# A change to a kernel

A Trainium2 kernel in Tile. Each change is traced through the code before it is run; then its result is given, and at the end why.

## The inputs

From the reference program:

~~~python
D_MODEL = 1024
BATCH = 1
SEQ = 512
DEPTH = 1
PLE_DIM = 256
MIX_WIDTH = D_MODEL
ATTN_WIDTH = MIX_WIDTH // 2
CONV_WIDTH = MIX_WIDTH - ATTN_WIDTH
V_DIM = 64
NOPE_DIM = 64
ROPE_DIM = 32
N_ATTN_HEADS = ATTN_WIDTH // V_DIM
Q_RANK = D_MODEL // 4
KV_RANK = D_MODEL // 4
N_CONV_GROUPS = 8
CONV_K = 3
IN_COLS = Q_RANK + KV_RANK + ROPE_DIM + 3 * CONV_WIDTH
D_FF = ((8 * D_MODEL // 3 + 255) // 256) * 256
ROPE_THETA = 10000.0
Q_BLOCK = 128
EPS = 1e-6
DEPTH_2 = 2
CHUNK = 64
N_MIXERS = 2
RET_HEADS = 4
RET_DK = D_MODEL // RET_HEADS
RET_DV = 2 * RET_DK
RET_QK = RET_HEADS * RET_DK
RET_VW = RET_HEADS * RET_DV
ROPE_BASE = 10000.0
ATT_HEADS = 16
ATT_DH = D_MODEL // ATT_HEADS
PAST_CHUNKS = 8
BAND_PAST = PAST_CHUNKS * CHUNK
BAND = (PAST_CHUNKS + 1) * CHUNK
MAX_REL = 256
REL_TABLE = MAX_REL + CHUNK
D_FF_2 = 4 * D_MODEL
_drawn_inputs = setup_inputs
def setup_inputs(seed=0):
    out = dict(first_inputs(seed))
    for name, value in second_inputs(seed + 1).items():
        if name != "x":
            out[name + "_2"] = value
    return out
def setup_inputs(seed=0):
    import zlib
    import numpy as np
    out = dict(_drawn_inputs(seed))
    spreads = {}
    factors = {'ple_norm': 3.065,
     'mix_norm_g_2': 4.024,
     'ret_gn_g_2': 8.0,
     'att_rel_bias_2': 8.0,
     'mlp_norm_g_2': 3.259}
    for name, (base, spread) in spreads.items():
        noise = np.random.default_rng([zlib.crc32(name.encode()), seed]).standard_normal(out[name].shape)
        drawn = base * np.exp(spread * noise) if base else spread * noise
        out[name] = __import__('jax').numpy.asarray(drawn.astype(out[name].dtype))
    for name, factor in factors.items():
        out[name] = (out[name] * factor).astype(out[name].dtype)
    return out
~~~

## The kernel

This version passes the check below. Parts that the changes do not touch are left out, as marked.

~~~python
from contextlib import ExitStack
import concourse.bass as bass
import concourse.tile as tile
from concourse import mybir
from concourse._compat import with_exitstack
F32 = mybir.dt.float32
F32R = mybir.dt.float32r
I32 = mybir.dt.int32
AF = mybir.ActivationFunctionType
ALU = mybir.AluOpType
AX = mybir.AxisListType
P = 128
T = 512
NT = T // P
D = 1024
KT = D // P
EPS = 1e-6
HW = 80
N_E = (19, 11)
W_OUT = (8, 2, 2, 13, 13)
DOWN = (12, 1, 3, 10, 12)
HC = 100
HE = 60
HT = 30
PER = (14, 10, 6)
OUT = (6, 6)
LAT = (6, 6, 12, 6, 5, 8, 2)
HID = (0, 9)
N_RET = (8, 5)
N_MLP = ((9, 8), (14, 6))
N_CH = (14, 12)
GG = (6, 7, 6)
FIN = (5, 8)
CO = (4, 11)
IDLE = 8
PER2 = (10,) * 8 + (13, 10, 9) + (10,) * 5 + (3,)
BIG = 1.0e30
MAGIC = 12582912.0
INV2PI = (0.15911865234375, 3.628432750701904e-05, 6.4192136051133275e-09, 1.4246381851990009e-12)
GAINS = [
    ("mix_pre", 8), ("q_norm", 2), ("kv_norm", 2), ("conv_w", 12), ("attn_gn", 4), ("conv_gn", 4),
    ("mix_post", 8), ("ffn_pre", 8), ("ffn_post", 8), ("ple", 8), ("mix0", 8), ("mix1", 8),
    ("ret_gn", 16), ("mlp0", 8), ("mlp1", 8), ("final", 8),
]
GOFF = {}
_n = 0
for _name, _cnt in GAINS:
    GOFF[_name] = _n
    _n += _cnt
NGAIN = _n
@with_exitstack
def kernel_body(
    ctx: ExitStack,
    tc: tile.TileContext,
    xT, pT, pos, gains, ident_c, trig_c, causal_c, rope_c, decay_c, strips,
    w_lat, w_in, w_uqk, w_uv, w_oa, w_oc, w_gu, w_gate, w_up, w_down, w_ple_proj, w_pg, w_ple_gate,
    r_qkg, r_v, r_out, a_qk, a_v, a_out, m_w1, m_w2,
    outT,
):
    nc = tc.nc
    act, dve, pe, sp = nc.scalar, nc.vector, nc.tensor, nc.sync
    const = ctx.enter_context(tc.tile_pool(name="const", bufs=1))
    wpool = ctx.enter_context(tc.tile_pool(name="wpool", bufs=3))
    ppool = ctx.enter_context(tc.tile_pool(name="ppool", bufs=22))
    tpool = ctx.enter_context(tc.tile_pool(name="tpool", bufs=8))
    spool = ctx.enter_context(tc.tile_pool(name="spool", bufs=2))
    dpool = ctx.enter_context(tc.tile_pool(name="dpool", bufs=1, space=bass.MemoryType.DRAM))
    psum = ctx.enter_context(tc.tile_pool(name="psum", bufs=8, space=bass.MemoryType.PSUM))
    ctx.enter_context(tc.manual_schedule(engines={mybir.EngineType.PE}))
    def pair():
        return ppool.tile([P, 2, T], F32R, tag="p", name="pair")
    def tmp(dt=F32):
        return tpool.tile([P, T], dt, tag="t", name="tmp")
    def bank(n=T):
        return psum.tile([P, n], F32, tag="b", name="bank")
    def small(n=NT, dt=F32, tag="sm"):
        return spool.tile([P, n], dt, tag=tag, name="small", bufs=12 if tag == "sm" else 4)
    def f32(ap):
        return ap.bitcast(F32)
    def g_(name, i):
        c = GOFF[name] + i
        return gn[:, c:c + 1]
    def mul(out, a, b):
        dve.tensor_tensor(out=out, in0=a, in1=b, op=ALU.mult)
    def add(out, a, b):
        dve.tensor_tensor(out=out, in0=a, in1=b, op=ALU.add)
    def sub(out, a, b):
        dve.tensor_tensor(out=out, in0=a, in1=b, op=ALU.subtract)
    def copy(out, a):
        act.activation(out, a, AF.Copy)
    def split(dst, src, rows=slice(0, P)):
        copy(dst[rows, 0, :], src[rows, :])
        sub(dst[rows, 1, :], src[rows, :], f32(dst[rows, 0, :]))
    def split_gain(src, gain, dst=None, tok=slice(0, T)):
        dst = pair() if dst is None else dst
        act.activation(dst[:, 0, tok], src[:, tok], AF.Copy, scale=gain)
        dve.scalar_tensor_tensor(out=dst[:, 1, tok], in0=src[:, tok], scalar=gain, in1=f32(dst[:, 0, tok]),
                                 op0=ALU.mult, op1=ALU.subtract)
        return dst
    def apply_norm(dst, src, gain, r):
        dve.scalar_tensor_tensor(out=dst, in0=src, scalar=gain, in1=r, op0=ALU.mult, op1=ALU.mult)
    def weight_tiles(pool=None):
        raw = wpool.tile([P, 8 * P], F32, tag="wr", name="wr")
        return [raw] + [(pool or wpool).tile([P, 8 * P], F32R, tag=t, name=t) for t in ("wh", "wl")]
    def load_weights(t, src, c):
        raw, hi, lo = t
        sp.dma_start(raw[:, c], src[:, c])
        with tc.high_priority(offset=HW):
            copy(hi[:, c], raw[:, c])
            sub(lo[:, c], raw[:, c], f32(hi[:, c]))
    def weights(src, n=8 * P):
        t = weight_tiles()
        load_weights(t, src, slice(0, n))
        return t[1:]
    def rows(src, mt, k0=0, nk=8):
        return src[mt * P:(mt + 1) * P, k0 * P:(k0 + nk) * P]
    def mm3(out, ah, al, bh, bl, start, stop):
        pe.matmul(out, lhsT=ah, rhs=bh, start=start, stop=False)
        pe.matmul(out, lhsT=al, rhs=bh, start=False, stop=False)
        pe.matmul(out, lhsT=ah, rhs=bl, start=False, stop=stop)
    ALL = slice(0, T)
    HALVES = (slice(0, T // 2), slice(T // 2, T))
    def units(out, w, cols, acts, start=True, stop=True, tok=ALL):
        hi, lo = w
        n = len(acts)
        for i, (c, a) in enumerate(zip(cols, acts)):
            mm3(out[:, tok], hi[:, c:c + P], lo[:, c:c + P], a[:, 0, tok], a[:, 1, tok],
                start and i == 0, stop and i == n - 1)
            if i < n - 1:
                yield
# ... lines 131 to 150 left out
            w = loaded[kk]
            for k in range(2):
                a = acts[2 * kk + k]
                for m in range(4):
                    c = slice(k * T + m * P, k * T + (m + 1) * P)
                    mm3(outs[m][:, tok], w[0][:, c], w[1][:, c], a[:, 0, tok], a[:, 1, tok],
                        kk + k == 0, kk == KT // 2 - 1 and k == 1)
                    yield
    def units_tok(outs, src, r0, acts):
        nk = len(acts)
        for kk in range(nk // 2):
            w = weights(src[(r0 + kk) * P:(r0 + kk + 1) * P, :])
            for t in range(NT):
                ts = slice(t * P, (t + 1) * P)
                for k in range(2):
                    a = acts[2 * kk + k]
                    c = slice(k * T, (k + 1) * T)
                    mm3(outs[t], a[:, 0, ts], a[:, 1, ts], w[0][:, c], w[1][:, c],
                        kk + k == 0, 2 * kk + k == nk - 1)
                    if 2 * kk + k < nk - 1 or t < NT - 1:
                        yield
    def pull(gen, n):
        for _ in range(n):
            next(gen, None)
    def drain(gen):
        for _ in gen:
            pass
    K8 = [k * P for k in range(KT)]
    class Norm:
        def __init__(self, n, t0=0, nt=NT, acc=None):
            self.n, self.nt = n, nt
            self.tok = slice(t0 * P, (t0 + nt) * P)
            self.acc, self.r, self.col = acc, None, None
            self.eps = acc is not None
            self.waiting = []
        def square(self, src):
            w = self.nt * P
            if self.acc is None:
                self.acc = tmp()[:, :w]
                act.activation(self.acc, src, AF.Square)
            else:
                t = tmp()[:, :w]
                act.activation(t, src, AF.Square)
                if self.eps:
                    add(self.acc, self.acc, t)
                else:
                    dve.scalar_tensor_tensor(out=self.acc, in0=self.acc, scalar=self.n * EPS / P, in1=t,
                                             op0=ALU.add, op1=ALU.add)
                    self.eps = True
        def column(self):
            ps = bank()
            for t in range(self.nt):
                ts = slice(t * P, (t + 1) * P)
                pe.transpose(ps[:, ts], self.acc[:, ts], ident)
            with tc.high_priority(offset=HC):
                self.root(ps)
        def root(self, ps):
            s, u, y, z, w = (small(dt=d, tag=g)[:, :self.nt] for d, g in
                             ((F32, "sm"), (F32, "sm"), (I32, "smi"), (F32, "sm"), (F32, "sm")))
            stt, n = dve.scalar_tensor_tensor, self.n
# ... lines 211 to 220 left out
            stt(out=w, in0=u, scalar=5.0, in1=z, op0=ALU.add, op1=ALU.mult)
            self.col = w
        def spread(self, sbuf=True):
            ps = bank()[:, :self.nt * P]
            for t in range(self.nt):
                pe.transpose(ps[:, t * P:(t + 1) * P], self.col[:, t:t + 1].to_broadcast([P, P]), ident)
            self.r = ps
            if sbuf:
                self.r = spool.tile([P, T], F32, tag="rb", name="rb", bufs=3)
                with tc.high_priority(offset=HC):
                    copy(self.r, ps)
            for f in self.waiting:
                f()
        def then(self, f):
            if self.r is None:
                self.waiting.append(f)
            else:
                f()
        def run(self, gen, a=10, b=8):
            pull(gen, a)
            self.column()
            pull(gen, b)
            self.spread()
    class SplitNorm:
        def __init__(self, n):
            self.whole = Norm(n)
        def square(self, src):
            self.whole.square(src)
        def fold(self):
            acc = self.whole.acc
            self.halves = [Norm(self.whole.n, t, 2, acc[:, t * P:(t + 2) * P]) for t in (0, 2)]
    class Head:
        def __init__(self, qp, kp, rws, strip, scale, vps, c, done, on_act=False, stacked=0):
            self.on_act, self.stacked = on_act, stacked
            self.qp, self.kp, self.rws, self.strip, self.scale = qp, kp, rws, strip, scale
            self.vps, self.c, self.done = vps, c, done
            self.mx, self.sm, self.rs = small(), small(), small()
            self.s = {}
            self.pt = None
        def scores(self, i):
# ... lines 261 to 271 left out
            dve.tensor_tensor_reduce(out=s[:, :n], in0=ps[:, :n], in1=self.strip[:, T - n:T], scale=-self.scale,
                                     scalar=3.0e38, op0=ALU.add, op1=ALU.min, accum_out=self.mx[:, col])
            act.activation(s[:, :n], s[:, :n], AF.Exp, bias=self.mx[:, col], scale=-1.0,
                           accum_out=self.sm[:, col])
            dve.reciprocal(self.rs[:, col], self.sm[:, col])
            if self.on_act:
                act.activation(s[:, :n], s[:, :n], AF.Copy, scale=self.rs[:, col])
            else:
                dve.tensor_scalar(s[:, :n], s[:, :n], self.rs[:, col], None, ALU.mult)
        def turn(self, i, ptp):
            if self.pt is None:
                self.pt = [ptp.tile([P, 13 * P], F32R, tag=f"pt{e}", name="pt") for e in range(2)]
# ... lines 284 to 293 left out
        def pv(self):
            po = bank()
            for j in range(NT):
                v = self.vps[j][:, self.c:self.c + P]
                ks = slice(4 * j * P, (3 * j + NT) * P)
                both = (po[:, j * P:], v, self.pt[0][:, ks])
                one = (po[:64, j * P:], v[:, :64], self.pt[1][:, ks])
                for o, a, b in (both, one) if j < NT - 1 else (one, both):
                    pe.matmul(o, lhsT=a, rhs=b, start=j == 0 and a is v, stop=j == NT - 1 and a is v)
            self.done(po)
    def join(dst, po):
        t = tmp()
        copy(t[:64, :], po[64:, :])
        add(dst, po[:64, :], t[:64, :])
    def value_tile(pool, ps, col=None):
        if pool is None:
            v = pair().rearrange("p e t -> p (e t)")
        else:
            v = pool.tile([P, 2 * T], F32R, tag="v", name="v", bufs=4)
        v4 = v.rearrange("p (h e d) -> p h e d", e=2, d=64)
        s3 = ps.rearrange("p (h d) -> p h d", d=64)
        if col is None:
            copy(v4[:, :, 0, :], s3)
            sub(v4[:, :, 1, :], s3, f32(v4[:, :, 0, :]))
        else:
            act.activation(v4[:, :, 0, :], s3, AF.Copy, scale=col)
            dve.scalar_tensor_tensor(out=v4[:, :, 1, :], in0=s3, scalar=col, in1=f32(v4[:, :, 0, :]),
                                     op0=ALU.mult, op1=ALU.subtract)
        return v
    def attention(n, head, fill, per, ptp, last, ahead=lambda h: None):
        prev = None
        for h in range(n + 1):
# ... lines 326 to 333 left out
                prev.pv()
            if cur:
                pull(fill, 1)
                cur.scores(1)
                cur.scores(0)
                if h + 1 < n:
                    ahead(h + 1)
                pull(fill, per(h) - 5)
                cur.turn(3, ptp)
                pull(fill, 1)
                cur.turn(2, ptp)
                pull(fill, 1)
                cur.turn(1, ptp)
                cur.turn(0, ptp)
            prev = cur
    gn = const.tile([P, NGAIN], F32, name="gn", tag="gn")
    xs = []
    for kt in range(KT):
        t = const.tile([P, T], F32, name=f"x{kt}", tag=f"x{kt}")
        xs.append(t)
    act.dma_start(gn, gains)
    act.dma_start(xs[0], xT[:P, :])
    warm = small(1)
    dve.memset(warm, 0.0)
    copy(warm, warm)
    idle = wpool.tile([P, 8 * P], F32R, tag="wl", name="idle")
    dve.memset(f32(idle[:, :T]), 0.0)
    zero = bank()
    for _ in range(IDLE):
        pe.matmul(zero, lhsT=idle[:, :P], rhs=idle[:, :T], start=True, stop=True)
    ident = const.tile([P, P], F32, name="ident", tag="ident")
    pp, es, n_e, es_t = [], [], Norm(D), []
    def embed_load():
        for k in range(2):
            pr = pair()
            raw = tmp()
            act.dma_start(raw, pT[k * P:(k + 1) * P, :])
            split(pr, raw)
            pp.append(pr)
    def embed(n):
        for mt in range(len(es), len(es) + n):
            if mt % 2 == 0:
                w = weights(w_ple_proj[(mt // 4) * P:(mt // 4 + 1) * P, mt % 4 * 2 * P:(mt % 4 + 2) * 2 * P], 4 * P)
            ps = bank()
            yield from units(ps, w, K8[:2] if mt % 2 == 0 else K8[2:4], pp)
            y = f32(es_t[mt // 2][:, mt % 2, :])
            with tc.high_priority(offset=HE):
                copy(y, ps)
            es.append(y)
            if mt >= 6:
                n_e.square(y)
            yield
    ys, ys_t, mixed = [], [], []
    n_post = SplitNorm(D)
    with tc.tile_pool(name="m1", bufs=1) as m1, tc.tile_pool(name="pt1", bufs=1) as ptp:
        tcst = m1.tile([P, 1], F32, name="tcst", tag="tcst")
        posi = m1.tile([P, 64], I32, name="posi", tag="posi")
        causal = m1.tile([P, T], F32, name="causal", tag="causal")
        n_x = Norm(D)
        hn = []
        def first_in(kt):
            if kt > 0:
                sp.dma_start(xs[kt], xT[kt * P:(kt + 1) * P, :])
            if kt == 3:
                sp.dma_start(tcst, trig_c)
                sp.dma_start(posi, pos)
                sp.dma_start(ident, ident_c)
            if kt == KT - 1:
                sp.dma_start(causal, causal_c)
            return split_gain(xs[kt], g_("mix_pre", kt))
        lat_ps = [bank() for _ in range(4)]
        drain(units4(lat_ps, w_lat, hn, first_in))
        for kt in range(KT):
            n_x.square(xs[kt])
        trig = m1.tile([P, T], F32, name="trig", tag="trig")
        def angles():
            posf, ang, k_, fr, acc, al = (m1.tile([P, 64], F32, name=f"a{i}", tag=f"a{i}") for i in range(6))
            ah = m1.tile([P, 64], F32R, name="ah", tag="ah")
            sc = m1.tile([P, 3, 64], F32, name="sc", tag="sc")
# ... lines 413 to 426 left out
            for i, off in enumerate((0.25, 0.5, 0.0)):
# ... lines 428 to 430 left out
                sub(sc[:, i, :], fr, k_)
            act.activation(sc, sc, AF.Sin, scale=6.2831850)
            hbm = dpool.tile([8, 16, 3, 64], F32, name="hbm", tag="hbm")
            nc.gpsimd.dma_start(hbm.rearrange("b f i n -> (b f) i n"), sc)
# ... lines 435 to 439 left out
        keys = [[pair(), pair()] for _ in range(2)]
        krs, conv, late, vps = [], [], [], []
        n_conv = Norm(512)
        def rotated_keys(i):
            for e, rw in enumerate((slice(64, 128), slice(0, 64))):
                split(keys[i][e], krs[0], rw)
        def first_fill():
            w = weights(rows(w_in, 0))
            ps = bank()
            yield from units(ps, w, K8, hn)
            def key_rope(ps=ps):
                z, z2 = tmp(), tmp()
                kr = m1.tile([P, T], F32, name="kr", tag="kr")
                mul(z, ps, n_x.r)
                mul(z, z, trig)
                copy(z2[0:32, :], z[32:64, :])
                add(kr[0:32, :], z[0:32, :], z2[0:32, :])
                for r0 in (32, 64, 96):
                    copy(kr[r0:r0 + 32, :], kr[0:32, :])
                krs.append(kr)
                rotated_keys(0)
            late.append(key_rope)
            yield
            for c in range(4):
                zz = []
                for part in (1, 2, 0):
                    w = weights(rows(w_in, 1 + 4 * part + c))
                    ps = bank()
                    yield from units(ps, w, K8, hn)
                    def gate(ps=ps, part=part, c=c, zz=zz):
                        if part == 1:
                            zz.append(tmp())
                            copy(zz[0], ps)
                        elif part == 2:
                            u = zz[0]
                            mul(u, ps, u)
                            mul(u, u, r_sq)
                            y = m1.tile([P, T], F32, name=f"conv{c}", tag=f"conv{c}")
                            conv.append(y)
                            dve.tensor_scalar(y, u, g_("conv_w", c), None, ALU.mult)
                            for k in (1, 2):
                                dve.scalar_tensor_tensor(out=y[:, k:], in0=u[:, :T - k],
                                                         scalar=g_("conv_w", 4 * k + c), in1=y[:, k:],
                                                         op0=ALU.mult, op1=ALU.add)
                        else:
                            y = conv[c]
                            mul(y, ps, y)
                            mul(y, y, n_x.r)
                            n_conv.square(y)
                    if vps:
                        gate()
                    else:
                        late.append(gate)
                    yield
        fill = first_fill()
        lat = {}
        n_lat = [Norm(256), Norm(256)]
        zs = []
        def latents():
            for m in range(4):
                z = tmp()
                mul(z, lat_ps[m], n_x.r)
                n_lat[m // 2].square(z)
                zs.append(z)
        n_x.then(latents)
        n_x.run(fill, *LAT[:2])
        pull(fill, LAT[2])
        n_lat[0].column()
        n_lat[1].column()
        pull(fill, LAT[3])
        for i in (1, 0):
            n_lat[i].spread()
            nm = ("q_norm", "kv_norm")[i]
            lat[nm] = []
            for j in range(2):
                t = tmp()
                apply_norm(t, zs[2 * i + j], g_(nm, j), n_lat[i].r)
                pr = pair()
                split(pr, t)
                lat[nm].append(pr)
        r_sq = m1.tile([P, T], F32, name="r_sq", tag="r_sq")
# ... lines 521 to 523 left out
        att = [m1.tile([P, T], F32, name=f"att{i}", tag=f"att{i}") for i in range(4)]
# ... lines 525 to 527 left out
        def project(h):
            if h == 2:
                rotated_keys(1)
            if h % 2 == 0:
                wq[0] = weights(w_uqk[(h // 2) * P:(h // 2 + 1) * P, :], 6 * P)
                ps = bank()
                yield from units(ps, wq[0], K8[:2], lat["kv_norm"])
                for e in range(2):
                    rw = slice(64 * e, 64 * e + 64)
                    k = keys[h // 2 % 2][e]
                    copy(k[rw, 0, :], ps[rw, :])
                    sub(k[rw, 1, :], ps[rw, :], f32(k[rw, 0, :]))
                yield
            ps = bank()
            yield from units(ps, wq[0], K8[2:4] if h % 2 == 0 else K8[4:6], lat["q_norm"])
            raw = tmp()
            nope, turned = (slice(0, 64), slice(64, 128))[::1 if h % 2 == 0 else -1]
            copy(raw[nope, :], ps[nope, :])
            mul(raw[turned, :], ps[turned, :], trig[turned, :])
            qs[h] = pair()
            split(qs[h], raw)
            yield
        def conv_out():
            for mt in range(KT):
                if mt % 2 == 0:
                    w = weights(rows(w_oc, mt // 2))
                    ys_t.append(pair())
                ps = bank()
                yield from units(ps, w, K8[mt % 2 * 4:mt % 2 * 4 + 4], mixed)
                ys.append(f32(ys_t[-1][:, mt % 2, :]))
                n_conv.then(lambda y=ys[-1], ps=ps: mul(y, ps, n_conv.r))
                yield
        def mixer_fill():
            for h in range(1, 7):
                yield from project(h)
                if h == 6:
                    embed_load()
                for _ in range(left * h // 6 - left * (h - 1) // 6):
                    next(fill, None)
                    yield
            yield from fill
            es_t.append(pair())
            for c in range(4):
                mixed.append(split_gain(conv[c], g_("conv_gn", c)))
            yield from project(7)
            yield from embed(2)
            co = conv_out()
            for _ in range(CO[0]):
                next(co)
                yield
            n_conv.column()
            for _ in range(CO[1]):
                next(co)
                yield
            n_conv.spread()
            yield from co
        def mla_head(h):
            def done(po):
                join(att[h // 2][64 * (h % 2):64 * (h % 2) + 64, :], po)
                if h % 2:
                    n_att.square(att[h // 2])
            return Head(qs.pop(h), keys[h // 2 % 2][h % 2], slice(0, P), causal, 96 ** -0.5, vps, h * P, done, True)
        first = project(0)
        pull(first, 2)
        banks = [bank() for _ in range(NT)]
        values = units_tok(banks, w_uv, 0, lat["kv_norm"])
        pull(values, LAT[6])
        drain(first)
        drain(values)
        vps += [value_tile(None, ps) for ps in banks]
        for f in late:
            f()
        pull(fill, LAT[5])
        left = 13 * KT - sum(LAT[:6])
        mf = mixer_fill()
        per = [left * (h + 1) // 6 - left * h // 6 + 2 + h % 2 * 2 for h in range(6)]
        attention(8, mla_head, mf, lambda h: per[h] if h < 6 else PER[h - 6], ptp, PER[2])
        pull(mf, OUT[0])
        n_att.column()
        drain(mf)
        heads = []
        for i in range(4):
            heads.append(split_gain(att[i], g_("attn_gn", i)))
        def out_unit(mt, ps, w, tok):
            yield from units(ps, w, K8[mt % 2 * 4:mt % 2 * 4 + 4], heads, tok=tok)
            def evacuate():
                y, t = ys[mt][:, tok], tmp()[:, tok]
                mul(t, ps[:, tok], n_att.r[:, tok])
                add(y, y, t)
                (n_post if tok == ALL else n_post.halves[HALVES.index(tok)]).square(y)
            n_att.then(evacuate)
            yield
        def att_out():
            for mt in range(5):
                if mt % 2 == 0:
                    w = weights(rows(w_oa, mt // 2))
                yield from out_unit(mt, bank(), w, ALL)
            ws = [w] + [weights(rows(w_oa, 3))] * 2
            ps3 = [bank() for _ in ws]
            n_post.fold()
            for tok in HALVES:
                for k in range(3):
                    yield from out_unit(5 + k, ps3[k], ws[k], tok)
        out = att_out()
        pull(out, OUT[1])
        n_att.spread()
        pull(out, 32 + W_OUT[0] - OUT[1])
        n_post.halves[0].column()
        drain(out)
    ff = tc.tile_pool(name="ff", bufs=3, reuse_waits="tile")
    ffp = ff.__enter__()
    def post_norm_add(norm, ys, gname, nxt):
        tok = norm.tok
        for mt in range(KT):
            t = tmp()
            apply_norm(t[:, tok], ys[mt][:, tok], g_(gname, mt), norm.r)
            add(xs[mt][:, tok], xs[mt][:, tok], t[:, tok])
            nxt(mt, tok)
    def boundary(norm, ys, gname, nxt, fill, counts, src, acts, loaded):
# ... lines 647 to 657 left out
        post_norm_add(b, ys, gname, nxt)
        drain(first)
        drain(fill)
        return banks, units4(banks, src, acts, loaded=loaded, tok=b.tok)
    es_t += [pair(), pair()]
    hn = [pair() for _ in range(KT)]
    def ffn_in(mt, tok):
        split_gain(xs[mt], g_("ffn_pre", mt), hn[mt], tok)
    w4 = load4(w_gu, 1, pool=ffp)
    banks, rest = boundary(n_post, ys, "mix_post", ffn_in, embed(4), W_OUT, w_gu, hn, w4)
    n_x = Norm(D)
    for mt in range(KT):
        n_x.square(xs[mt])
    drain(rest)
    accs = []
    n_post = SplitNorm(D)
    for y in es:
        n_e.square(y)
    def hidden(hid, pg, pu):
        tg, tu = tmp(), tmp()
        mul(tg, pg, n_x.r)
        act.activation(tg, tg, AF.Silu)
        mul(tu, pu, n_x.r)
        mul(tu, tu, tg)
        pr = pair()
        split(pr, tu)
        hid.append(pr)
    def hidden_group(hid, tiles):
        for i in tiles:
            ps = []
            for src in (w_gate, w_up):
                w = weights(rows(src, i))
                ps.append(bank())
                yield from units(ps[-1], w, K8, hn)
                if src is w_up:
                    n_x.then(lambda ps=ps: hidden(hid, *ps))
                yield
    h0 = 0
    for nh in (8, 8, 6):
        hid = []
        if h0 == 0:
            for i in range(2):
                n_x.then(lambda i=i: hidden(hid, banks[i], banks[2 + i]))
            gen = hidden_group(hid, range(2, nh))
            n_x.run(gen, *HID)
            drain(gen)
        else:
            drain(hidden_group(hid, range(h0, h0 + nh)))
        last = h0 + nh == 22
        for mt in range(KT - 3 if last else KT):
            w = weights(rows(w_down, mt, h0, nh), nh * P)
            ps = bank()
            drain(units(ps, w, K8[:nh], hid))
            if h0 == 0:
                y = ffp.tile([P, T], F32, name=f"f{mt}", tag=f"f{mt}", bufs=1)
# ... lines 713 to 718 left out
        if last:
            ws = [weights(rows(w_down, mt, h0, nh), nh * P) for mt in range(KT - 3, KT)]
            ps3 = [bank() for _ in ws]
            n_post.fold()
            def down_last(norm):
                tok = norm.tok
                for mt in range(KT - 3, KT):
                    w, ps = ws[mt - KT + 3], ps3[mt - KT + 3]
                    yield from units(ps, w, K8[:nh], hid, tok=tok)
                    add(accs[mt][:, tok], accs[mt][:, tok], ps[:, tok])
                    norm.square(accs[mt][:, tok])
                    yield
            drain(down_last(n_post.halves[0]))
            second = down_last(n_post.halves[1])
            pull(second, DOWN[0])
            n_post.halves[0].column()
            drain(second)
        h0 += nh
    es_t.append(pair())
    hx = [pair() for _ in range(KT)]
    def ple_in(mt, tok):
        copy(hx[mt][:, 0, tok], xs[mt][:, tok])
        sub(hx[mt][:, 1, tok], xs[mt][:, tok], f32(hx[mt][:, 0, tok]))
    w4 = load4(w_pg, 1, pool=ffp)
    banks, rest = boundary(n_post, accs, "ffn_post", ple_in, embed(2), DOWN, w_pg, hx, w4)
    def embed_add(ps, mt):
        t = tmp()
        act.activation(t, ps, AF.Sigmoid)
        mul(t, t, es[mt])
        add(xs[mt], xs[mt], t)
    class Next:
        def __init__(self, gname):
            self.gname, self.norm, self.hn = gname, Norm(D), [None] * KT
        def take(self, mt):
            self.hn[mt] = split_gain(xs[mt], g_(self.gname, mt))
            self.norm.square(xs[mt])
    nx = Next("mix0")
    n_e.run(rest, *N_E)
    for mt in range(KT):
        apply_norm(es[mt], es[mt], g_("ple", mt), n_e.r)
    drain(rest)
    for mt in range(KT):
        if mt >= 4:
            w = weights(rows(w_ple_gate, mt - 4))
            banks.append(bank())
            drain(units(banks[mt], w, K8, hx))
        embed_add(banks[mt], mt)
        if mt > 0:
            nx.take(mt - 1)
    nx.take(KT - 1)
    ff.__exit__(None, None, None)
    def mlp(i, now, nxt):
        norm, hn = now.norm, now.hn
        def square_relu(hid, ps):
            t = tmp()
            mul(t, ps, norm.r)
            dve.scalar_tensor_tensor(out=t, in0=t, scalar=0.0, in1=t, op0=ALU.max, op1=ALU.mult)
            pr = pair()
            split(pr, t)
            hid.append(pr)
        def group(hid, grp):
            if grp == 0:
                two = [(bank(), weights(rows(m_w1, i * 32 + j))) for j in range(2)]
                parts = [units(ps, w, K8, hn) for ps, w in two]
                for _ in range(2 * KT - 2):
                    next(parts[_ % 2])
                    yield
                for (ps, _), part in zip(two, parts):
                    drain(part)
                    norm.then(lambda ps=ps: square_relu(hid, ps))
                    yield
            for j in range(2 if grp == 0 else 0, 8):
                w = weights(rows(m_w1, i * 32 + grp * 8 + j))
                ps = bank()
                yield from units(ps, w, K8, hn)
                norm.then(lambda ps=ps: square_relu(hid, ps))
                yield
        for grp in range(4):
            hid = []
            gen = group(hid, grp)
            if grp == 0:
                norm.run(gen, *N_MLP[i])
            drain(gen)
            ends = grp == 3 and nxt is None
            for mt in range(KT - 3 if ends else KT):
                w = weights(rows(m_w2, i * KT + mt, grp * 8))
                ps = bank()
                drain(units(ps, w, K8, hid))
                add(xs[mt], xs[mt], ps)
                if ends:
                    final.square(xs[mt])
                elif grp == 3:
                    nxt.take(mt)
            if ends:
                finish(hid, [weights(rows(m_w2, i * KT + mt, grp * 8)) for mt in range(KT - 3, KT)])
    final = SplitNorm(D)
    def finish(hid, ws):
        ps3 = [bank() for _ in ws]
        def product(norm):
            tok = norm.tok
            for w, ps, x in zip(ws, ps3, xs[KT - 3:]):
                yield from units(ps, w, K8, hid, tok=tok)
                add(x[:, tok], x[:, tok], ps[:, tok])
                norm.square(x[:, tok])
                yield
        def output(norm, out):
# ... lines 825 to 830 left out
            for mt in range(KT):
                o = out[mt // 2][:, mt % 2, tok]
                if norm is a:
                    apply_norm(o, xs[mt][:, tok], g_("final", mt), norm.r)
                elif mt in (5, 7):
                    nc.gpsimd.tensor_tensor(out=o, in0=o, in1=r, op=ALU.mult)
                else:
                    mul(o, o, rows_)
                if mt % 2:
                    dst = outT[(mt - 1) * P:(mt + 1) * P, tok].rearrange("(e p) t -> p e t", e=2)
                    (sp, act)[mt // 2 % 2].dma_start(dst, out[mt // 2][:, :, tok])
        final.fold()
        a, b = final.halves
        drain(product(a))
        second = product(b)
        pull(second, FIN[0])
# ... lines 847 to 849 left out
        output(a, out)
        drain(second)
        b.column()
        for mt in range(KT):
            act.activation(out[mt // 2][:, mt % 2, b.tok], xs[mt][:, b.tok], AF.Copy, scale=g_("final", mt))
        output(b, out)
    with tc.tile_pool(name="m2", bufs=1, reuse_waits="tile") as m2:
        cs = []
        for i in range(2):
            t = m2.tile([P, T], F32, name=f"rc{i}", tag=f"rc{i}")
            act.dma_start(t, rope_c[i * P:(i + 1) * P, :])
            cs.append(t)
        norm, hn = nx.norm, nx.hn
        norm.then(lambda: [mul(t, t, norm.r) for t in cs])
        qks, decs = {}, {}
        def query_key(h):
            decs[h] = m2.tile([P, T], F32, name="dec", tag="dec", bufs=2)
            act.dma_start(decs[h], decay_c[h * P:(h + 1) * P, :])
            qks[h] = []
            for base in (0, 8):
                ps = []
                def turn(ps=ps):
                    t1, t2, t3 = tmp(), tmp(), tmp()
                    mul(t1, ps[0], cs[0])
                    mul(t2, ps[1], cs[1])
                    sub(t1, t1, t2)
                    mul(t2, ps[0], cs[1])
                    mul(t3, ps[1], cs[0])
                    add(t2, t2, t3)
                    for t in (t1, t2):
                        pr = pair()
                        split(pr, t)
                        qks[h].append(pr)
                for e in range(2):
                    w = weights(rows(r_qkg, base + 2 * h + e))
                    ps.append(bank())
                    yield from units(ps[e], w, K8, hn)
                    if e:
                        norm.then(turn)
                    yield
        def values(h):
            banks = [bank() for _ in range(NT)]
            drain(units_tok(banks, r_v, 4 * h, hn))
            vps = []
            for t in range(NT):
                v, s = tmp(), small(1, tag="s1")
                act.activation(v, banks[t], AF.Copy, scale=norm.col[:, t:t + 1], accum_out=s)
                dve.tensor_scalar(s, s, -1.0 / T, None, ALU.mult)
                pr = m2.tile([P, 2, T], F32R, tag="rv", name="rv", bufs=8)
                act.activation(pr[:, 0, :], v, AF.Identity, bias=s)
                dve.scalar_tensor_tensor(out=pr[:, 1, :], in0=v, scalar=s, in1=f32(pr[:, 0, :]),
                                         op0=ALU.add, op1=ALU.subtract)
                vps.append(pr)
            return vps
        def retain(h):
            qk = qks.pop(h)
            pts = []
            for j in range(NT):
# ... lines 908 to 916 left out
                pr = m2.tile([P, 2, T], F32R, tag="rv", name="rv", bufs=8)
# ... lines 918 to 937 left out
        def gates(h, gnorm, os_, ys):
            for e in range(4):
                w = weights(rows(r_qkg, 16 + 4 * h + e))
                ps = bank()
                yield from units(ps, w, K8, hn)
                t = tmp()
                mul(t, ps, norm.r)
                act.activation(t, t, AF.Silu)
                def finish(t=t, e=e):
                    mul(t, t, gnorm.r)
                    dve.scalar_tensor_tensor(out=t, in0=os_[e], scalar=g_("ret_gn", 4 * h + e), in1=t,
                                             op0=ALU.mult, op1=ALU.mult)
                    pr = pair()
                    split(pr, t)
                    ys.append(pr)
                gnorm.then(finish)
                yield
        nx = Next("mlp0")
        gen = query_key(0)
        norm.run(gen, *N_RET)
        drain(gen)
        for h in range(4):
            if h % 2 == 0:
# ... lines 961 to 974 left out
            if h % 2:
                for mt in range(KT):
                    w = weights(rows(r_out, mt, 4 * (h - 1)))
                    ps = bank()
                    drain(units(ps, w, K8, ys))
                    add(xs[mt], xs[mt], ps)
                    if h == 3:
                        nx.take(mt)
    now, nx = nx, Next("mix1")
    mlp(0, now, nx)
    with tc.tile_pool(name="m3", bufs=2, reuse_waits="tile") as m3, tc.tile_pool(name="pt3", bufs=1) as ptp:
        norm, hn = nx.norm, nx.hn
        outs, vv, qks = {}, {}, {}
        kls = []
        for i in range(3):
            kl = m3.tile([P, 2, T], F32R, name=f"kl{i}", tag=f"kl{i}", bufs=1)
# ... lines 991 to 993 left out
        def values8(c):
            banks = [bank() for _ in range(NT)]
            yield from units_tok(banks, a_v, 4 * c, hn)
            norm.then(lambda: vv.update({c: [value_tile(m3, banks[t], norm.col[:, t:t + 1])
                                             for t in range(NT)]}))
            yield
        def project2(hp):
            qk = []
            for base, sc in ((0, 0.125), (8, 1.0)):
                w = weights(rows(a_qk, base + hp))
                ps = bank()
                yield from units(ps, w, K8, hn)
                t = tmp()
                dve.scalar_tensor_tensor(out=t, in0=ps, scalar=sc, in1=norm.r, op0=ALU.mult, op1=ALU.mult)
                pr = pair()
                for e in range(2):
                    here, there = (slice(0, 64), slice(64, 128))[::1 if e == 0 else -1]
                    copy(pr[here, e, :], t[here, :])
                    if base == 0:
                        sub(pr[there, e, :], t[here, :], f32(pr[here, e, :]))
                    else:
                        copy(pr[there, e, :], t[here, :])
                qk.append(pr)
                if base == 0:
                    yield
            kl = kls[hp % 3]
            for e in range(2):
                rw = slice(64 * e, 64 * e + 64)
                sub(kl[rw, e, :], t[rw, :], f32(pr[rw, e, :]))
            qks[hp] = qk[0], (qk[1], kl)
            yield
        nx = Next("mlp1")
        def output(pairs, final):
            for mt in range(KT):
                w = weights(rows(a_out, mt, pairs[0], len(pairs)), len(pairs) * P)
                ps = bank()
                yield from units(ps, w, K8, [outs[p] for p in pairs])
                add(xs[mt], xs[mt], ps)
                if final:
                    nx.take(mt)
                yield
        def chunk_fill():
            for hp in (2, 3, 4):
                yield from project2(hp)
            yield from values8(1)
            for hp in (5, 6, 7):
                yield from project2(hp)
            yield from output(range(5), False)
        otmp, bias = {}, {}
        def load_strip(h):
            bias[h] = m3.tile([P, T], F32, name="strip", tag="strip", bufs=1)
            act.dma_start(bias[h], strips[h * P:(h + 1) * P, :])
        def chunk_head(h):
            hp, e = h // 2, h % 2
            strip = bias.pop(h)
            rw = slice(64 * e, 64 * e + 64)
            def done(po):
                if e == 0:
                    otmp[hp] = tmp()
                join(otmp[hp][rw, :], po)
                if e == 1:
                    outs[hp] = pair()
                    split(outs[hp], otmp.pop(hp))
            return Head(*qks[hp], rw, strip, 1.0, vv[h // 8], (h % 8) * P, done, False, e + 1)
        gen = values8(0)
        norm.run(gen, *N_CH)
        drain(gen)
        for hp in range(2):
            drain(project2(hp))
        cf = chunk_fill()
        load_strip(0)
        attention(16, chunk_head, cf, lambda h: PER2[h], ptp, PER2[16], load_strip)
        drain(cf)
        drain(output(range(5, 8), True))
    mlp(1, nx, None)
_INS = ["xT", "pT", "pos", "gains", "ident_c", "trig_c", "causal_c", "rope_c", "decay_c", "strips",
        "w_lat", "w_in", "w_uqk", "w_uv", "w_oa", "w_oc", "w_gu", "w_gate", "w_up", "w_down", "w_ple_proj",
        "w_pg", "w_ple_gate",
        "r_qkg", "r_v", "r_out", "a_qk", "a_v", "a_out", "m_w1", "m_w2"]
def _constants():
    import numpy as np
    f32 = np.float32
    half = 16
    inv = (1.0 / np.power(f32(10000.0), np.arange(half, dtype=f32) / f32(half))).astype(f32)
    trig = np.tile(inv, 8).reshape(128, 1)
    p = np.arange(128)[:, None]
    u = np.arange(512)[None, :]
    causal = np.where(u - 384 > p, f32(-BIG), f32(0.0)).astype(f32)
# ... lines 1082 to 1092 left out
def _layout(i):
    import numpy as np
    def tiles(w):
        k, m = w.shape
        return w.reshape(k // 128, 128, m // 128, 128).transpose(2, 1, 0, 3).reshape(m, k)
    def vtiles(w):
        k, m = w.shape
        return w.reshape(k // 256, 2, 128, m // 512, 512).transpose(3, 0, 2, 1, 4).reshape(-1, 1024)
    def halves(w):
        return w.reshape(4, 128, 4, 2, 128).transpose(2, 1, 3, 0, 4).reshape(-1, 1024)
    def pieces(w):
        m = w.shape[1]
        return w.reshape(2, 128, m // 512, 4, 128).transpose(2, 1, 3, 0, 4).reshape(-1, 1024)
    a = {}
    a["xT"] = i["x"][0].T
    a["pT"] = i["p"][0, 0].T
    a["pos"] = np.repeat(i["positions"].reshape(8, 1, 64), 16, 1).reshape(128, 64)
# ... lines 1110 to 1146 left out
    a["r_qkg"] = tiles(np.concatenate([w[:, :2048], w[:, 4096:]], 1))
# ... lines 1148 to 1156 left out
def kernel(**inputs):
# ... lines 1158 to 1165 left out
    for name in _INS:
        a = _np.ascontiguousarray(laid[name])
        arrays[f"in_{name}_dram"] = a
        args.append(nc.dram_tensor(f"in_{name}_dram", a.shape, _mybir.dt.from_np(a.dtype), kind="ExternalInput").ap())
    args.append(nc.dram_tensor("out_0_dram", (1024, 512), F32, kind="ExternalOutput").ap())
# ... lines 1171 to 1176 left out
~~~

## The check

Each version is built for the chip and then run in the instruction-level simulator with its race detector on. The run must end, and the outputs must be finite and agree with the reference within bounds. A version can fail by a data race, a semaphore race, a deadlock, NaN or inf, wrong values, a read of memory that it has not written, or a refusal by the build. The simulator fills memory that was never written with NaN and refuses most reads of bytes that still belong to an earlier tile. Tile gives a tile its slot at its first write; tiles of one tag take their slots in the order in which the code first writes them, while other ready work may be reordered; a deadlock over slots is found when the kernel is built.

## Change 1, to the kernel above

~~~diff
--- before.py
+++ after.py
@@ -26,7 +26,7 @@
 OUT = (6, 6)
 LAT = (6, 6, 12, 6, 5, 8, 2)
 HID = (0, 9)
-N_RET = (8, 5)
+N_RET = (14, 6)
 N_MLP = ((9, 8), (14, 6))
 N_CH = (14, 12)
 GG = (6, 7, 6)
@@ -77,6 +77,8 @@
         return spool.tile([P, n], dt, tag=tag, name="small", bufs=12 if tag == "sm" else 4)
     def f32(ap):
         return ap.bitcast(F32)
+    def preload(func, ap):
+        act.activation(small(1, tag="s1"), ap, func)
     def g_(name, i):
         c = GOFF[name] + i
         return gn[:, c:c + 1]
@@ -169,6 +171,14 @@
                         kk + k == 0, 2 * kk + k == nk - 1)
                     if 2 * kk + k < nk - 1 or t < NT - 1:
                         yield
+    def together(parts, ends):
+        for i in range(2 * KT - 2):
+            next(parts[i % 2])
+            yield
+        for part, end in zip(parts, ends):
+            drain(part)
+            end()
+            yield
     def pull(gen, n):
         for _ in range(n):
             next(gen, None)
@@ -352,7 +362,7 @@
         t = const.tile([P, T], F32, name=f"x{kt}", tag=f"x{kt}")
         xs.append(t)
     act.dma_start(gn, gains)
-    act.dma_start(xs[0], xT[:P, :])
+    sp.dma_start(xs[0], xT[:P, :])
     warm = small(1)
     dve.memset(warm, 0.0)
     copy(warm, warm)
@@ -567,10 +577,15 @@
                     yield
             yield from fill
             es_t.append(pair())
-            for c in range(4):
-                mixed.append(split_gain(conv[c], g_("conv_gn", c)))
             yield from project(7)
-            yield from embed(2)
+            emb = embed(2)
+            for i in range(4):
+                next(emb)
+                yield
+                if i == 1:
+                    for c in range(4):
+                        mixed.append(split_gain(conv[c], g_("conv_gn", c)))
+            drain(emb)
             co = conv_out()
             for _ in range(CO[0]):
                 next(co)
@@ -595,6 +610,7 @@
         drain(first)
         drain(values)
         vps += [value_tile(None, ps) for ps in banks]
+        preload(AF.Exp, n_lat[1].col[:, :1])
         for f in late:
             f()
         pull(fill, LAT[5])
@@ -779,14 +795,8 @@
         def group(hid, grp):
             if grp == 0:
                 two = [(bank(), weights(rows(m_w1, i * 32 + j))) for j in range(2)]
-                parts = [units(ps, w, K8, hn) for ps, w in two]
-                for _ in range(2 * KT - 2):
-                    next(parts[_ % 2])
-                    yield
-                for (ps, _), part in zip(two, parts):
-                    drain(part)
-                    norm.then(lambda ps=ps: square_relu(hid, ps))
-                    yield
+                yield from together([units(ps, w, K8, hn) for ps, w in two],
+                                    [lambda ps=ps: norm.then(lambda: square_relu(hid, ps)) for ps, _ in two])
             for j in range(2 if grp == 0 else 0, 8):
                 w = weights(rows(m_w1, i * 32 + grp * 8 + j))
                 ps = bank()
@@ -880,6 +890,12 @@
                         pr = pair()
                         split(pr, t)
                         qks[h].append(pr)
+                if h + base == 0:
+                    ws = [weights(rows(r_qkg, e)) for e in range(2)]
+                    ps += [bank(), bank()]
+                    yield from together([units(p, w, K8, hn) for p, w in zip(ps, ws)],
+                                        [lambda: None, lambda turn=turn: norm.then(turn)])
+                    continue
                 for e in range(2):
                     w = weights(rows(r_qkg, base + 2 * h + e))
                     ps.append(bank())
@@ -1057,6 +1073,7 @@
             return Head(*qks[hp], rw, strip, 1.0, vv[h // 8], (h % 8) * P, done, False, e + 1)
         gen = values8(0)
         norm.run(gen, *N_CH)
+        preload(AF.Exp, norm.col[:, :1])
         drain(gen)
         for hp in range(2):
             drain(project2(hp))
~~~

### Trace

1. Hunks in order.
- `N_RET` becomes `(14, 6)`: the pull counts around `column()` and `spread()` in the retention entry.
- `preload(func, ap)`: new ACT activation into `small(1, tag="s1")`, a [P,1] F32 tile of `spool`.
- `together(parts, ends)`: a generator, 14 alternating units and then two endings.
- `xs[0]` is loaded from the sp queue instead of act.
- `mixer_fill`: the four `mixed` pairs (tag "p") move behind `project(7)` and behind the first embed tile.
- `preload(AF.Exp, n_lat[1].col[:, :1])` after `vps`.
- MLP group 0 goes through `together`.
- `query_key(0)`, base 0, goes through `together` with two banks and two weight sets.
- `preload(AF.Exp, norm.col[:, :1])` after `norm.run(gen, *N_CH)`.

2. `N_RET` with `query_key(0)`. `units` over 8 activations yields 7 times and finishes on the eighth step. In `together`, trips i=0..13 call parts 0,1,0,1,...; after i=13 each part has run 7 units and stands at its seventh yield. Pull 14 ends there, and `column()` puts four transposes on PE. Pull 15 drains part 0 (unit 7, `stop`), and its ending does nothing. Pull 16 drains part 1, and its ending calls `norm.then(turn)`. Pulls 17 to 20 run four units of base 8, e=0. Then `spread()` runs. The generator's total is 16 + 16 = 32 yields, so 20 pulls never exhaust it.

3. Does `turn` see both banks? `def turn(ps=ps)` binds the list object, and `ps += [bank(), bank()]` extends that same object in place. At the call `ps[0]` and `ps[1]` exist and both groups are issued. `ends[1]` binds `turn=turn` at creation, so the redefinition for base 8 does not replace it.

4. Does `turn` use `cs` before it is scaled? At pull 16 `norm.r` is None, so `turn` joins `waiting`, where `norm.then(lambda: [mul(t, t, norm.r) for t in cs])` was put first, before the generator started. `for f in self.waiting` runs the scaling and then `turn`. Base 8's `turn` comes after `spread` and runs at once; `qks[0]` still gets base 0's two pairs before base 8's two.

5. Banks and weights there. Live before `turn` can run: two products, the `column` bank, base 8's e=0 bank and the `spread` bank, five of eight. Earlier banks were freed by `embed_add`, which reads no later PE work. Two interleaved groups are open at once; the Trainium skill's PSUM page warns that a second first matmul clears the bits of its own bank and quadrants, but here each group has its own bank, since each `bank()` is [P, 512] F32, 2 KiB. Weights: sets for e=0 and e=1 occupy two of three slots, base 8's e=0 takes the third, and base 8's e=1 waits for set 0, whose last reader is pull 15, earlier in PE order. Rows are `e`, equal to `base + 2*h + e` at h=0, base=0.

6. Can the transposes in `column()` wait on something behind them? `acc` is produced by `nx.take(0..7)`, which depend on `xs` after `embed_add`, all issued earlier on PE. `hn[7]` is first needed at pull 15, and was filled by `nx.take(KT - 1)`.

7. MLP group. `lambda ps=ps: norm.then(lambda: square_relu(hid, ps))`: the inner lambda takes the outer parameter, so each ending keeps its own bank. The 14 trips, two drains and two yields equal the removed loop. `drain` is defined below `together` in the same body, but is looked up at call time, after its definition.

8. `mixer_fill`. `embed(2)` starts with `es` empty: mt=0, then 1. With two activations each tile yields once inside `units` and once after its copy: four yields. i=0 ends after unit 0; i=1 ends after unit 1 and the copy into `es_t[0]`; on the next pull the `mixed` loop runs; i=2 and i=3 are mt=1; `drain(emb)` finishes. The yield count stays four, so `PER` alignment holds. `conv_out()` first runs after that, with `mixed` holding four pairs.

9. Is `conv[c]` final when `mixed` is written? `yield from fill` precedes, and with `vps` filled each `gate()` runs at once, so `mul(y, y, n_x.r)` is written before `split_gain` reads it. The relocation only moves the read later, and no later line writes `conv`.

10. Could the altered order of first writes on tag "p" block? Old order: four `mixed`, `qs[7]`, `es_t[0]`. New: `qs[7]`, `es_t[0]`, four `mixed`. At `qs[7]`: keys 2 (`keys[0]` is read last by head 5's scores), values 4, the q latents 2, `pp` 2 and the queries of heads 6 and 7: about 12; `es_t[0]` makes 13. The eight `hn` pairs end with `fill`, and the kv latents end with `project(6)`, both earlier on PE. By the time `mixed` asks for four, at most 17, the q latents also end in `project(7)`, earlier on PE. Each wait points backwards. Later totals match those of the old order, as the same tiles are alive.

11. First preload. Who writes `n_lat[1].col`? `n_lat[1].column()` calls `root`, which ends `self.col = w`, and `stt(out=w, ...)` is printed. `spread` reads it before, so the tile holds data. Its slot is of tag "sm" with 12 buffers; between the column and the preload no printed line writes another "sm" tile apart from that root itself (lines 521 to 527 are left out). The added read prolongs the tile on ACT only, and waits on no later PE work. The output [P,1] in "s1" has four buffers and no reader; a slot in that tag is freed after the write.

12. Value: `col` is a reciprocal root mean square, so exp stays finite unless the latents' rms falls below about 1/88. `root` is partly left out; nothing printed suggests that. The result enters no output. ACT takes an SBUF [P,1] input and Exp legally; the Trainium skill's ScalarE page has the table load placed by the compiler, so the switch costs time, not values.

13. Second preload: `norm.run` has set `norm.col`, which `values8` reads as well. Heads write their "sm" tiles only later, in `attention`; `values8(1)` already kept `col` alive into that phase, so the preload extends nothing. Retention's "s1" tiles are done by then.

14. `xs[0]` on sp: its reader `split_gain(xs[0], ...)` follows a tracked write; `gn` still comes on act. Completion is waited on by semaphore from Tile, so the choice of queue supplies no ordering that is lost.

15. Weighing. No step left a fault. The riskiest new access is `turn` reading two interleaved banks and `cs`, closed by `for f in self.waiting` in registration order and by `ps +=` extending the bound list. Remaining doubt: slot pressure in left-out lines of `attention`. The forecast is that the version passes.

Verdict before the run: it passes the check (chance of passing: 90 in 100).

### Result

The version passed the check. It also gave the right result on a Trainium2 chip.

## Why change 1 passed

A near version deadlocked:

~~~text
DeadlockException: Deadlock detected!
Tile pair_1073 (needed by I-1074, InstActivation from kernel.py::92) is waiting for a slot of tag 'p' of pool 'ppool' (bufs=22); all of that tag's slots are held by pair_122, pair_132, pair_166, pair_176, pair_210, pair_217, pair_251, pair_259, pair_372, pair_373, pair_374, pair_375, pair_585, pair_590, pair_602, pair_607, pair_716, pair_719, pair_722, pair_725, pair_742, pair_996.
Tile wh_1428 (needed by I-1431, InstActivation from kernel.py::92) is waiting for a slot of tag 'wh' (without tag= or offset=, a tile's tag is its name) of pool 'wpool' (bufs=3); all of that tag's slots are held by wh_1175, wh_1206, wh_1304.
[cut]
~~~

From that version to this one:

~~~diff
--- before.py
+++ after.py
@@ -497,5 +497,4 @@
                             mul(y, y, n_x.r)
                             n_conv.square(y)
-                            mixed.append(split_gain(y, g_("conv_gn", c)))
                     if vps:
                         gate()
@@ -580,5 +579,12 @@
             es_t.append(pair())
             yield from project(7)
-            yield from embed(2)
+            emb = embed(2)
+            for i in range(4):
+                next(emb)
+                yield
+                if i == 1:
+                    for c in range(4):
+                        mixed.append(split_gain(conv[c], g_("conv_gn", c)))
+            drain(emb)
             co = conv_out()
             for _ in range(CO[0]):
~~~

The tightest place is tag "p", 22 slots. The passing version writes the four `mixed` pairs only after `yield from fill`, `project(7)` and the first embed tile. The eight `hn` pairs are read last in `fill`, so they are free by then. At `qs[7]` about 12 slots are in use, 13 with `es_t[0]` and at most 17 with `mixed`.

The near version had `mixed.append(split_gain(y, g_("conv_gn", c)))` inside `gate`. Each such pair is held from its gate until `conv_out`, and the first three are written while `hn` is still needed. Its message shows all 22 slots held. By number and order, 20 are likely the `hn` eight, `keys` four, latents four and values four. Likely at least one of pair_742 and pair_996 is a `mixed` pair. The blocked pair_1073 is written by an `InstActivation` on the same line as wh_1428's write, hence by `copy`. That makes it likely a query in `project`, written through `split`. PE order is fixed by `manual_schedule`, so the `fill` units that would free `hn` stand behind work that needs that query.

The deciding rule comes from the code's order and the message: a first write must not wait for a slot whose last reader stands on PE behind work that needs the tile being written.

The trace in hindsight. The forecast was right. Step 10 decided it: "The eight `hn` pairs end with `fill`", and its count of 12, 13, then at most 17 of 22 holds up on recount. Step 15 named `turn` as the riskiest access, though the near version's run shows the "p" slots as the narrow place. The pass settles for this build the doubts over left-out lines: step 11's "sm" tiles around 521 to 527, step 12's `root`, and slot pressure in `attention`.

To carry over. When a tile's first write moves within a fixed PE order, count the tag's slots at that point, including tiles whose last reader is still ahead, and check that every slot it must wait for is released by work that does not stand behind work needing the new tile.
